# A change to a kernel

A Trainium2 kernel in Tile. Each change is traced through the code before it is run; then its result is given, and at the end why.

## The inputs

From the reference program:

~~~python
D_MODEL = 1024
BATCH = 1
SEQ = 2048
DEPTH = 1
EPS = 1e-6
NEG_INF = -1e30
A_HEADS = 8
A_HEAD_DIM = 64
A_WIDTH = A_HEADS * A_HEAD_DIM
DILATED_PATTERNS = ((128, 1), (512, 4), (2048, 16))
A_BLOCK = 64
REL_BUCKETS = 32
REL_MAX_DISTANCE = 1024
B_HEADS = 8
B_Q_LORA = 256
B_KV_LORA = 128
B_QK_NOPE = 64
B_QK_ROPE = 32
B_V_DIM = 64
B_WIDTH = B_HEADS * B_V_DIM
ROPE_THETA = 10000.0
B_Q_BLOCK = 128
MIX_WIDTH = A_WIDTH + B_WIDTH
IN_PROJ_WIDTH = 3 * A_WIDTH + B_Q_LORA + B_KV_LORA + B_QK_ROPE
N_GROUPS = 4
EXPERTS_PER_GROUP = 8
N_EXPERTS = N_GROUPS * EXPERTS_PER_GROUP
TOP_K_IN_GROUP = 2
EXPERT_FF = 256
MOE_BLOCK = 128
kernel_name = "hymba_dilated_mla_hmoe_encoder"
_drawn_inputs = setup_inputs
def setup_inputs(seed: int = 0) -> dict:
    key = jax.random.key(seed)
    ks = jax.random.split(key, 24)
    f32 = jnp.float32
    nrm = lambda k, shape, fan_in: jax.random.normal(k, shape, f32) * (fan_in ** -0.5)
    gain = lambda k, shape: 1.0 + 0.02 * jax.random.normal(k, shape, f32)
    return {
        "x": jax.random.normal(ks[0], (BATCH, SEQ, D_MODEL), f32),
        "g_attn_norm": gain(ks[1], (DEPTH, D_MODEL)),
        "w_in": nrm(ks[2], (DEPTH, D_MODEL, IN_PROJ_WIDTH), D_MODEL),
        "rel_bias": 0.5 * jax.random.normal(ks[3], (REL_BUCKETS, A_HEADS), f32),
        "g_q_latent": gain(ks[4], (DEPTH, B_Q_LORA)),
        "w_q_up": nrm(ks[5], (DEPTH, B_Q_LORA, B_HEADS * (B_QK_NOPE + B_QK_ROPE)), B_Q_LORA),
        "g_kv_latent": gain(ks[6], (DEPTH, B_KV_LORA)),
        "w_kv_up": nrm(ks[7], (DEPTH, B_KV_LORA, B_HEADS * (B_QK_NOPE + B_V_DIM)), B_KV_LORA),
        "g_out_a": gain(ks[8], (DEPTH, A_WIDTH)),
        "g_out_b": gain(ks[9], (DEPTH, B_WIDTH)),
        "w_out": nrm(ks[10], (DEPTH, MIX_WIDTH, D_MODEL), MIX_WIDTH),
        "g_ffn_norm": gain(ks[11], (DEPTH, D_MODEL)),
        "w_router_group": nrm(ks[12], (DEPTH, D_MODEL, N_GROUPS), D_MODEL),
        "b_router_group": 0.01 * jax.random.normal(ks[13], (DEPTH, N_GROUPS), f32),
        "w_router_expert": nrm(ks[14], (DEPTH, D_MODEL, N_EXPERTS), D_MODEL),
        "b_router_expert": 0.01 * jax.random.normal(ks[15], (DEPTH, N_EXPERTS), f32),
        "w_gate": nrm(ks[16], (DEPTH, N_EXPERTS, D_MODEL, EXPERT_FF), D_MODEL),
        "w_up": nrm(ks[17], (DEPTH, N_EXPERTS, D_MODEL, EXPERT_FF), D_MODEL),
        "w_down": nrm(ks[18], (DEPTH, N_EXPERTS, EXPERT_FF, D_MODEL), EXPERT_FF),
        "g_final": gain(ks[19], (D_MODEL,)),
    }
def setup_inputs(seed=0):
    import zlib
    import numpy as np
    out = dict(_drawn_inputs(seed))
    spreads = {}
    factors = {'g_q_latent': 3.161,
     'g_out_a': 3.303,
     'g_out_b': 3.027,
     'g_ffn_norm': 2.773,
     'b_router_group': 5.816,
     'b_router_expert': 6.113,
     'g_final': 2.838}
    for name, (base, spread) in spreads.items():
        noise = np.random.default_rng([zlib.crc32(name.encode()), seed]).standard_normal(out[name].shape)
        drawn = base * np.exp(spread * noise) if base else spread * noise
        out[name] = __import__('jax').numpy.asarray(drawn.astype(out[name].dtype))
    for name, factor in factors.items():
        out[name] = (out[name] * factor).astype(out[name].dtype)
    return out
~~~

## The kernel

This version passes the check below. Parts that the changes do not touch are left out, as marked.

~~~python
import math
from contextlib import ExitStack
from itertools import chain
import numpy as np
import concourse.bass as bass
import concourse.tile as tile
from concourse import mybir
from concourse.ap import dram_disjoint_views
from concourse.masks import make_identity
F32 = mybir.dt.float32
F32R = mybir.dt.float32r
F16 = mybir.dt.float16
BF16 = mybir.dt.bfloat16
I32 = mybir.dt.int32
AF = mybir.ActivationFunctionType
ALU = mybir.AluOpType
AX = mybir.AxisListType
PSUM = bass.MemoryType.PSUM
S, D = 2048, 1024
NT = 16
# ... lines 21 to 28 left out
class K:
    def __init__(self, tc, io, dram):
        self.tc, self.nc, self.io, self.dram = tc, tc.nc, io, dram
    def rsqrt(self, pool, out, ss, n, inv_n, name):
# ... lines 33 to 36 left out
        yi = y.bitcast(I32)
        nc.vector.tensor_single_scalar(t[:, 3].bitcast(I32), v.bitcast(I32), 1, op=ALU.logical_shift_right)
        nc.vector.tensor_scalar(yi, t[:, 3].bitcast(I32), -1.0, 1597463007.0, op0=ALU.mult, op1=ALU.add)
        nc.vector.tensor_scalar(v, v, -0.5, None, op0=ALU.mult)
        for it in range(3):
            dst = out if it == 2 else y
            if n == 1:
                nc.vector.tensor_scalar(a, y, y, v, op0=ALU.mult, op1=ALU.mult)
                nc.vector.tensor_scalar(dst, a, 1.5, y, op0=ALU.add, op1=ALU.mult)
            else:
                nc.vector.tensor_mul(a, y, y)
                nc.vector.tensor_mul(a, a, v)
                nc.vector.scalar_tensor_tensor(dst, a, 1.5, y, op0=ALU.add, op1=ALU.mult)
    def consts(self, ctx):
        nc, tc, io = self.nc, self.tc, self.io
        self.cp = ctx.enter_context(tc.tile_pool(name="consts", bufs=1))
        self.ident = self.cp.tile([128, 128], F32, name="ident")
        make_identity(nc, self.ident)
        self.css = self.cp.tile([128, 2, NT], F32, name="css")
        self.vbs = self.cp.tile([128, 2], F32, name="vb_scale")
        self.RF = self.cp.tile([128, 68], F32, name="rf")
        self.idx = self.cp.tile([128, E], I32, name="eidx")
        self.novf = self.cp.tile([128, 1], I32, name="novf")
        self.idx2 = self.cp.tile([128, 6], I32, name="eidx2")
        self.glat = self.cp.tile([128, 3], F32, name="glat")
        self.asc = self.cp.tile([128, 4, 2], F32, name="a_scale")
        self.mam = self.cp.tile([128, 6], F32, name="mla_norms")
# ... lines 64 to 66 left out
    def phase1(self):
        nc, tc, io, dr = self.nc, self.tc, self.io, self.dram
        x = io["x"][0].rearrange("(i c) d -> c i d", c=NT)
        w_in = io["w_in"][0].rearrange("(j p) n -> p j n", p=128)
        with ExitStack() as ctx:
            hp = ctx.enter_context(tc.tile_pool(name="hT", bufs=1))
            c3 = ExitStack()
# ... lines 74 to 86 stand in the diff
                for c0, w in cols:
                    nc.sync.dma_start(t.rearrange("p (j n) -> p j n", j=8)[:, :, n:n + w], w_in[:, :, c0:c0 + w])
                    n += w
                return t
            PASS = ((0, 0), (0, 1), (1, 0))
            wp = ctx.enter_context(tc.tile_pool(name="p1w", bufs=1))
            pt = ctx.enter_context(tc.tile_pool(name="p1pt", bufs=2, space=PSUM))
            pm = ctx.enter_context(tc.tile_pool(name="p1pm", bufs=4, space=PSUM))
            c1, c4 = ExitStack(), ExitStack()
            cev = c4.enter_context(tc.tile_pool(name="p1cev", bufs=2, side="right"))
            xp = c1.enter_context(tc.tile_pool(name="p1x", bufs=2))
            xts, xns = {}, {}
            def load_x(c):
                xts[c] = xp.tile([128, D], F32, name="x")
                nc.sync.dma_start(xts[c], x[c])
# ... lines 102 to 108 stand in the diff
            for h in range(2):
                r = rawp.tile([128, 2048], F32, name="raw")
                rv = r[:, :1664].rearrange("p (j n) -> p j n", j=4)
                nc.sync.dma_start(rv, w_in[:, 4 * h:4 * h + 4, 1536:1952])
                wraw.append(rv)
            load_x(1)
            nc.scalar.dma_start(rope, io["rope"])
            def norm_x(c):
                xn = xns[c] = xp.tile([128, D], F32, name="xn", bufs=3)
                ss = sm.tile([128, 2], F32, name="ss")
                nc.scalar.activation(xn, xts[c], AF.Square, accum_out=ss[:, 0:1])
                self.rsqrt(sm, ss[:, 1:2], ss[:, 0:1], 1, 1.0 / D, "rs")
                return ss[:, 1:2]
            def scale_x(c, rs):
                nc.vector.scalar_tensor_tensor(xns[c], xts[c], rs, gb, op0=ALU.mult, op1=ALU.mult)
                if c + 2 < NT:
                    load_x(c + 2)
            def stage_a(c):
                scale_x(c, norm_x(c))
            def stage_b(c):
                xn = xns.pop(c)
                for q in range(2):
                    ps = pt.tile([128, 4, 128], F32, name="pT")
# ... lines 132 to 139 stand in the diff
                for a, b in ((0, 0), (1, 0), (0, 1)):
                    for j in range(8):
                        nc.tensor.matmul(ps[:, :416], hT[a][:, j, c * 128:c * 128 + 128], wcv[b][:, j],
# ... lines 143 to 152 stand in the diff
                    nc.gpsimd.tensor_mul(t[:, i], u, v)
                nc.gpsimd.tensor_sub(x1, t[:, 0], t[:, 1])
# ... lines 155 to 165 stand in the diff
            stage_a(1)
            rs = norm_x(2)
            stage_c(0)
            stage_b(1)
            scale_x(2, rs)
            jobs = [("v", g) for g in range(2)] + [("qk", g) for g in range(4)]
            raws = {}
            ws = {}
            sps = {}
            def fetch(i):
                kind, g = jobs[i]
                raws[i] = load_raw([(1024 + 256 * g, 256)] if kind == "v" else
                                   [(128 * g, 128), (512 + 128 * g, 128)])
# ... lines 179 to 209 stand in the diff
                nc.vector.memset(am[:, 1:2], 0.0)
                jk = qkp.tile([128, 2048], BF16, name="qk_junk", bufs=1)
# ... lines 212 to 232 stand in the diff
                if c in (2, 4, 5, 6):
                    next(vb, None)
                if c == 8:
                    fetch(0)
                    fetch(1)
                if c == NT - 1:
                    c1.close()
                    qkp = ctx.enter_context(tc.tile_pool(name="p1qk", bufs=2))
                    sps["pool"] = c3.enter_context(tc.tile_pool(name="p1split", bufs=1))
# ... lines 242 to 245 left out
            css2 = self.css.rearrange("p a c -> p (a c)")
            nc.vector.tensor_scalar(self.css[:, 0], self.css[:, 0], 0.5, None, op0=ALU.mult)
            self.rsqrt(sm, css2, css2, 2 * NT, 1.0 / 128, "rq")
            vts = [ev.tile([128, 4, VW], F16, name=f"v_sb{i}", bufs=1) for i in range(2)]
            for t in vts:
                nc.vector.memset(t, 1.0)
            for i, (kind, g) in enumerate(jobs):
                w = ws.pop(i)
                if i == 2:
                    vc = self.v_copies()
                if i == len(jobs) - 1:
                    c3.close()
# ... lines 258 to 265 stand in the diff
                if kind == "v":
                    for c in range(NT):
                        ps = pm.tile([128, 512], F32, name="pm")
                        n = 0
                        for a, b in PASS:
                            for j in range(8):
# ... lines 272 to 283 stand in the diff
                            vt.rearrange("p h n -> p (h n)"))
                else:
                    for hh in range(2):
                        for n4 in range(4):
                            ps = pm.tile([128, 512], F32, name="pm")
                            n = 0
                            for a, b in PASS:
                                for j in range(8):
                                    nc.tensor.matmul(ps, w[b][:, j, hh * 128:hh * 128 + 128],
                                                     hT[a][:, j, n4 * 512:n4 * 512 + 512],
                                                     start=(n == 0), stop=(n == 23))
# ... lines 295 to 303 stand in the diff
                            for t in range(2):
                                nc.sync.dma_start(dr["qk"][2 * g + hh, t, :, n4 * 512:n4 * 512 + 512], qs[t])
    def pow2_scale(self, sm, psp, am, k, scale, inv_dram=None, inv=None, low=1e-30):
        nc = self.nc
        m = sm.tile([128, 8], F32, name="p2")
        ps = psp.tile([128, 4, 128], F32, name="pT")
# ... lines 310 to 330 stand in the diff
        va, v1, v1e, v4, v4e = (dr[n] for n in ("va", "v1", "v1e", "v4", "v4e"))
        for c in range(0, 16, 4):
            nc.sync.dma_start(AP(v1, 8 * c * R, [[8 * R, 4], [128 * R, 15], [1, 8 * R]]),
                              AP(va, (128 * c + 4) * R, [[128 * R, 4], [8 * R, 15], [1, 8 * R]]))
            yield
# ... lines 336 to 349 left out
    def vb_scale(self, pool, psp, sm):
# ... lines 351 to 355 left out
        am = self.cp.tile([128, 4], F32, name="vbmax")
        nc.vector.memset(am[:, 1:2], 0.0)
        yield
        nc.scalar.activation(j.rearrange("p (h n) -> p h n", h=8), w.rearrange("p (h n) -> p h n", h=8)[:, :, 64:128],
                             AF.Square, accum_out=am[:, 0:1])
        nc.vector.tensor_reduce(am[:, 2:3], g, axis=AX.X, op=ALU.max, apply_absolute_value=True)
        yield
        yield from self.pow2_scale(sm, psp, am, 128.0, self.vbs[:, 0:1], None, self.vbs[:, 1:2])
    def bias_tables(self, pool, hi, psp):
        nc, io, dr = self.nc, self.io, self.dram
        a = pool.tile([128, 2048], F32, name="raw")
        b = pool.tile([128, 2048], F32, name="raw")
        cols = {"oh1": (0, 713), "oh4": (720, 672), "oh16": (1400, 256)}
        for n, (c, w) in cols.items():
            nc.sync.dma_start(a[:33, c:c + w], io[n])
        rb = a[:33, 1700:1708]
        nc.vector.memset(rb, -1e30)
        nc.sync.dma_start(a[:32, 1700:1708], io["rel_bias"])
        yield
        oh = [hi[:33, i] for i in range(3)]
        for o, (c, w) in zip(oh, cols.values()):
            nc.vector.tensor_copy(o[:, 0:w], a[:33, c:c + w])
        rbh, rbl = hi[:33, 3, 0:8], hi[:33, 3, 16:24]
        nc.vector.tensor_copy(rbh, rb)
        nc.vector.tensor_sub(rbl, rb, rbh)
        yield
        def table(src, n, dst):
            ps = psp.tile([128, 512], F32, name="pT")
            nc.tensor.matmul(ps[:8, :n], rbh, src, start=True, stop=False)
            nc.tensor.matmul(ps[:8, :n], rbl, src, start=False, stop=True)
            nc.vector.tensor_copy(dst, ps[:8, :n])
        o1 = oh[0][:, 0:736].rearrange("p (d j) -> p d j", j=23)
        for y in range(8):
            sl = b[:8, (y % 4) * 496:(y % 4) * 496 + 496]
            table(o1[:, 0:31, 7 - y:23 - y], 496, sl)
            nc.sync.dma_start(AP(dr["t1"], y * 496, [[8 * 496, 8], [1, 496]]), sl)
            if y % 2:
                yield
        v4 = b[:8, 0:672]
        for d0, d1 in ((0, 4), (4, 7)):
            table(oh[1][:, d0 * 96:d1 * 96], (d1 - d0) * 96, v4[:, d0 * 96:d1 * 96])
        for aa in range(4):
            src = v4[:, (3 - aa) * 96:(7 - aa) * 96]
            nc.sync.dma_start(AP(dr["r4"], aa * 3072, [[384, 8], [1, 384]]), src)
        yield
        v16 = b[:8, 992:1248]
        table(oh[2][:, 0:256], 256, v16)
        nc.sync.dma_start(AP(dr["r16"], 0, [[256, 8], [1, 256]]), v16)
# ... lines 404 to 414 left out
    def pre4(self, step):
        nc, io = self.nc, self.io
        f = lambda t: t[:, 0:1536].rearrange("p (k n) -> p k n", k=2)
        if step == 0:
            self.wq = [f(self.pre2.tile([128, S], F32R, name=n)) for n in ("wq_hi", "wq_lo")]
            self.wqraw = f(self.pre2.tile([128, S], F32, name="wq_raw"))
# ... lines 421 to 423 left out
        else:
            k = step - 1
            g = self.glat[:, k:k + 1]
            nc.scalar.activation(self.wq[1][:, k], self.wqraw[:, k], AF.Square, scale=g, accum_out=self.mam[:, k:k + 1])
            nc.scalar.activation(self.wq[0][:, k], self.wqraw[:, k], AF.Copy, scale=g)
            nc.vector.scalar_tensor_tensor(self.wq[1][:, k], self.wqraw[:, k], g, self.wq[0][:, k],
                                           op0=ALU.mult, op1=ALU.subtract)
    def pre_b(self, step):
# ... lines 432 to 435 left out
        else:
            t = self.pre.tile([128, 8, 256], F32, name="t1").rearrange("p h n -> p (h n)")
            self.cs = t[:, 0:512].rearrange("p (a t n) -> p a t n", a=2, t=NT)
            nc.sync.dma_start(self.cs, io["rope"])
            t = self.pre2.tile([128, S], F32, name="wq_raw")
# ... lines 441 to 443 left out
    def load_qk(self, h, pool):
        nc, dr = self.nc, self.dram
        QA = self.Qs[h, 16] = pool.tile([128, S], F16, name="QA16")
        for t in range(2):
            nc.sync.dma_start(QA[64 * t:64 * t + 64], dr["qk"][h, t, 0:64])
        self.Ks[h] = [pool.tile([128, S], F16, name=n) for n in ("KA", "KB")]
# ... lines 450 to 452 left out
    def phase3(self):
        nc, tc, io, dr = self.nc, self.tc, self.io, self.dram
        self.pre2 = self.c_pre.enter_context(tc.tile_pool(name="p3pre2", bufs=1, side="right"))
        with ExitStack() as ctx:
            q1 = ctx.enter_context(tc.tile_pool(name="p3q", bufs=1))
            wk = ctx.enter_context(tc.tile_pool(name="p3w", bufs=3))
# ... lines 459 to 464 left out
            Qs, Ks, vs = self.Qs, self.Ks, {}
            def perm_q(h, pat, r):
                if r == 0:
                    Qs[h, pat] = q1.tile([128, S], F16, name=f"QA{pat}", bufs=1)
                Q, src = Qs[h, pat], Qs[h, 16]
                if pat == 1:
                    nc.scalar.activation(Q.rearrange("p (t c y) -> p t c y", c=16, y=8)[:, 4 * r:4 * r + 4],
                                         src.rearrange("p (c t y) -> p t c y", c=16, y=8)[:, 4 * r:4 * r + 4], AF.Copy)
                else:
                    nc.scalar.activation(
                        Q.rearrange("p (r t a y) -> p r t a y", r=4, t=4, a=4)[:, r],
                        src.rearrange("p (a r t y) -> p r t a y", a=4, r=4, t=4)[:, r], AF.Copy)
            def load_v(p):
                R = 8 * VW
                t = vp.tile([128, 63, 2, VW], F16, name="v")
                f = t.rearrange("p b h n -> p b (h n)")
                def ld(np_, b0, nb, src):
                    nc.sync.dma_start(f[:np_, b0:b0 + nb], AP(src, p * 2 * VW, [[R, np_], [np_ * R, nb], [1, 2 * VW]]))
                vs[p] = t
# ... lines 484 to 507 left out
            next(vl)
            next(vl)
# ... lines 510 to 512 left out
            list(vl)
# ... lines 514 to 517 left out
            SLOT = {(pat, w): n for pat in (16, 4, 1) for n, w in enumerate(w for p, ws in units if p == pat for w in ws)}
# ... lines 519 to 557 left out
            def qk(s):
                h, pat, ws = seq[s]
                Q = Qs[h, pat]
                KA, KB = Ks[h]
                ps = psS.tile([128, 512], F32, name="S")
                o = 0
                for w in ws:
                    _, nx, na, _ = geom(pat, w)
# ... lines 566 to 570 left out
                state[s] = {"S": ps, "n": o}
            def soft1(s):
# ... lines 573 to 578 left out
                for w in ws:
                    x0, nx, na, nh = geom(pat, w)
                    n = na * nx
                    tb = tab[:, h]
                    out, in0 = sb[:, o:o + n], d["S"][:, o:o + n]
                    if nh == 1:
                        tb = tb[:, ::-1]
                    elif pat == 4:
                        tb = tb.rearrange("p (a x) -> p a x", a=na)[:, :, ::-1][:, :, x0:x0 + nx]
                    else:
                        tb = tb.rearrange("p (a x) -> p a x", a=na)[:, :, x0:x0 + nx]
                    if nh == 2:
                        out, in0 = (t.rearrange("p (a x) -> p a x", a=na) for t in (out, in0))
                    nc.vector.tensor_tensor_reduce(
                        out, in0, tb, scale=-1.0, scalar=1e38, op0=ALU.add, op1=ALU.min,
                        accum_out=res[:, SLOT[pat, w], 65:66])
                    o += n
                d["sb"] = sb
            def soft2(s):
# ... lines 598 to 603 left out
                _, nx, na, nh = geom(pat, ws[0])
# ... lines 605 to 610 left out
                for i in range(nw):
                    dst = pp[:, i * n:i * n + n].rearrange("p (h a x) -> p h a x", h=2, a=na)
                    src = sb[:, i * n:i * n + n].rearrange("p (a h x) -> p h a x", h=2, a=na)
                    nc.gpsimd.tensor_sub(dst, src, res[:, s0 + i, 65:66, None, None].to_broadcast([128, 2, na, nx // 2]))
            def soft3(s):
                pp, n = state[s]["P"], state[s]["n"]
                nc.scalar.activation(pp[:, 0:n], pp[:, 0:n], AF.Exp, scale=self.asc[:, seq[s][0] // 2, 1:2])
            def trans(s):
# ... lines 619 to 621 left out
                hi = wk.tile([128, 4, 128], F16, name="phi", bufs=4)
                lo = wk.tile([128, 4, 128], F16, name="plo", bufs=4)
# ... lines 624 to 633 left out
                for _, i, _, nk in blocks:
# ... lines 635 to 638 left out
                for b0, b1, nk in runs:
                    nc.scalar.activation(hi[:nk, b0:b1], ps[:nk, b0:b1], AF.Copy)
                d["T"] = (hi, lo, blocks, runs, ps)
            def low(s):
                hi, lo, _, runs, ps = state[s]["T"]
                for b0, b1, nk in runs:
                    nc.vector.tensor_sub(lo[:nk, b0:b1], ps[:nk, b0:b1], hi[:nk, b0:b1])
            def pv(s):
                h, pat, ws = seq[s]
                d = state.pop(s)
                hi, lo, blocks = d["T"][:3]
                vt = vs[h // 2]
                u = s % U
                g0, g1 = next(g for g in GROUPS if g[0] <= u < g[1])
# ... lines 653 to 657 left out
                for wi, w in enumerate(ws):
                    bl = [x for x in blocks if x[0] == w]
                    o = ps[:, w0 + wi]
                    for n, (_, b, vb, nk) in enumerate(bl):
                        last = n == len(bl) - 1
                        V = vt[:nk, vb, h % 2]
                        nc.tensor.matmul(o, hi[:nk, b], V[:, 0:65], start=(n == 0), stop=False)
                        nc.tensor.matmul(o[:, 0:64], hi[:nk, b], V[:, 65:129], start=False, stop=False)
                        nc.tensor.matmul(o, lo[:nk, b], V[:, 0:65], start=False, stop=last)
                if u == g1 - 1:
                    idx = SLOT[pat, units[g0][1][0]]
                    nc.scalar.activation(results(h, pat)[:, idx:idx + nw, 0:65], ps[:, :nw], AF.Copy)
# ... lines 670 to 672 left out
            for s in range(NS + 5):
                if s < NS:
# ... lines 675 to 687 left out
                    if u == 5 and h % 2 == 0 and h // 2 + 1 < 4:
                        list(load_v(h // 2 + 1))
# ... lines 690 to 701 left out
                if 0 <= s - 4 < NS:
                    low(s - 4)
                if 0 <= s - 5 < NS:
                    pv(s - 5)
# ... lines 706 to 708 left out
    def qk_scales(self, sm, psp):
        nc = self.nc
        V = nc.vector
        t = sm.tile([128, 16], F32, name="qks", bufs=1)
        ps = psp.tile([128, 4, 128], F32, name="pT")
        nc.tensor.matmul(ps[:, 0, 0:6], self.ones, self.mam, start=True, stop=True)
        V.tensor_copy(t[:, 0:6], ps[:, 0, 0:6])
        g = self.mam[:, 5:6]
# ... lines 717 to 723 left out
        V.tensor_scalar(t[:, 8:10], t[:, 6:8], 16.0, 1e30, op0=ALU.max, op1=ALU.min)
        ti = t.bitcast(I32)
        V.tensor_scalar(ti[:, 8:10], ti[:, 8:10], 1, None, op0=ALU.logical_shift_right)
        V.tensor_scalar(ti[:, 8:10], ti[:, 8:10], float(127 << 22), None, op0=ALU.add)
        V.tensor_single_scalar(ti[:, 10:12], ti[:, 8:10], 0x7F800000, op=ALU.bitwise_and)
        V.tensor_scalar(self.mls.bitcast(I32)[:, 0:2], ti[:, 10:12], -1.0, float((127 + 14 + 127) << 23),
                        op0=ALU.mult, op1=ALU.add)
        V.tensor_scalar(ti[:, 12:14], ti[:, 10:12], -float(14 << 23), None, op0=ALU.add)
# ... lines 732 to 734 left out
    def mla(self):
# ... lines 736 to 738 left out
        with ExitStack() as ctx:
            self.open5()
            pq = ctx.enter_context(tc.tile_pool(name="p4q", bufs=1))
            pp = ctx.enter_context(tc.tile_pool(name="p4", bufs=1))
            names = ("Kh", "Kl", "Qh", "Ql")
            half = [self.slot(i, F16) for i in range(2)]
            QK = [{n: half[i // 2][:, S * (i % 2):S * (i % 2) + S] for i, n in enumerate(names)},
                  {n: pq.tile([128, S], F16, name=n) for n in names}]
            sq, sk, es, l64 = (self.mls[:, i:i + 1] for i in range(4))
# ... lines 748 to 750 left out
            VB = pp.tile([128, NT, 8, VW], F16, name="VB")
            vsc, vinv = self.vbs[:, 0:1], self.vbs[:, 1:2]
            sm = self.sm4 = ctx.enter_context(tc.tile_pool(name="p4sm", bufs=2))
            with ExitStack() as c2:
                self.mla_prep(c2, PASS, VB, ckvT, wkv, QK, vsc)
            self.c_pre.close()
            wk = ctx.enter_context(tc.tile_pool(name="p4w", bufs=3))
# ... lines 758 to 768 left out
            def prep(h, i):
                d = QK[h % 2]
                n4 = i // 2
                sl = slice(512 * n4, 512 * n4 + 512)
                ps = psX.tile([128, 512], F32, name="X")
# ... lines 774 to 777 left out
                else:
                    for j in range(4):
                        nc.tensor.transpose(ps[0:96, 128 * j:128 * j + 128], qraw[h][:, 4 * n4 + j], self.ident)
                    self.put_q(d, ps, sl)
            def maxpass(m, i):
# ... lines 783 to 791 left out
                nc.vector.tensor_reduce(part[m][:, qt, kc:kc + 1], ps, axis=AX.X, op=ALU.max)
                if kc == 3:
                    nc.vector.tensor_reduce(mz[m % 2][:, qt, 96:97], part[m][:, qt], axis=AX.X, op=ALU.max)
            def mrow(m):
                h, n = divmod(m, 4)
                ps = psX.tile([128, 512], F32, name="X")
# ... lines 798 to 802 left out
            def scores(s, j):
# ... lines 804 to 807 left out
                if j == 0:
                    state[s] = (psS.tile([128, 2, 512], F32, name="S"),)
# ... lines 810 to 815 left out
                if j == 1:
                    hi = wk.tile([128, 2, 512], F16, name="hi", bufs=4)
                    p32 = wk.tile([128, 2, 512], F32, name="p32")
                    lo = wk.tile([128, 2, 512], F16, name="lo", bufs=4)
# ... lines 820 to 822 left out
            def lows(s):
                hi, lo, p32 = state[s]
                nc.vector.tensor_sub(lo[:, :, 0:LV], p32[:, :, 0:LV], hi[:, :, 0:LV])
                nc.gpsimd.tensor_sub(lo[:, :, LV:512], p32[:, :, LV:512], hi[:, :, LV:512])
            def pv(s):
                m, kp = divmod(s, 8)
                h, n = divmod(m, 4)
                hi, lo, _ = state.pop(s)
# ... lines 831 to 896 left out
    def put_q(self, d, ps, sl):
        nc, sq = self.nc, self.mls[0:96, 0:1]
        nc.scalar.activation(d["Qh"][0:96, sl], ps[0:96], AF.Copy, scale=sq)
        nc.vector.scalar_tensor_tensor(d["Ql"][0:96, sl], ps[0:96], sq, d["Qh"][0:96, sl], op0=ALU.mult, op1=ALU.subtract)
    def mla_prep(self, ctx, PASS, VB, ckvT, wkv, QK, vsc):
        nc, tc, io, dr = self.nc, self.tc, self.io, self.dram
        wk = ctx.enter_context(tc.tile_pool(name="p2w", bufs=2))
        pt = ctx.enter_context(tc.tile_pool(name="p2t", bufs=2, space=PSUM))
        pq = ctx.enter_context(tc.tile_pool(name="p2q", bufs=2, space=PSUM))
        pv = ctx.enter_context(tc.tile_pool(name="p2v", bufs=1, space=PSUM))
# ... lines 907 to 912 left out
        raw2, cs, gkv = self.raw2, self.cs, self.glat[:, 2:3]
# ... lines 914 to 949 left out
            v = pv.tile([128, 8, 64], F32, name="pv")
# ... lines 951 to 966 left out
        def krows(n4):
# ... lines 968 to 971 left out
            src = ps[64:96].rearrange("p a b -> p (a b)")
# ... lines 973 to 987 left out
                qss["ps"] = px.tile([128, 4, 128], F32, name="xq")
# ... lines 989 to 1032 left out
    def ahead5(self, t):
        nc, tc, io, dr = self.nc, self.tc, self.io, self.dram
        wsrc = io["w_out"][0].rearrange("(a p j) n -> a p j n", a=2, p=128)
        hi, lo = self.wo
# ... lines 1037 to 1066 left out
        if t >= -30:
            m1, m2, m3, sq = self.merge1, self.merge2, self.merge3, self.squares
# ... lines 1069 to 1090 left out
    def funcs5(self):
# ... lines 1092 to 1098 left out
        wk = self.c5n.enter_context(tc.tile_pool(name="p5n", bufs=1, side="right"))
        sm = self.c5n.enter_context(tc.tile_pool(name="p5ns", bufs=3, side="right"))
# ... lines 1101 to 1114 left out
        def newton(ss, inv_n, pool, name, last=False):
# ... lines 1116 to 1124 left out
            for it in range(3):
                dst = o if it == 2 else y
# ... lines 1127 to 1172 left out
        def scale(c):
# ... lines 1174 to 1185 left out
        self.merge1, self.merge2, self.merge3, self.scale = merge1, merge2, merge3, scale
    def phase5(self):
# ... lines 1188 to 1198 left out
        sm = self.sm5 = self.c6.enter_context(tc.tile_pool(name="p5s", bufs=2))
        pr = self.c6.enter_context(tc.tile_pool(name="p5r", bufs=1, space=PSUM, side="right"))
        pgA = self.pgA = self.c6.enter_context(tc.tile_pool(name="p6g", bufs=1, space=PSUM, side="right"))
        with ExitStack() as ctx:
            ctx.push(self.c5n)
            wk = ctx.enter_context(tc.tile_pool(name="p5w", bufs=2))
            w2 = ctx.enter_context(tc.tile_pool(name="p5x", bufs=2))
# ... lines 1206 to 1208 left out
            pt = cps.enter_context(tc.tile_pool(name="p5t", bufs=2, space=PSUM))
# ... lines 1210 to 1212 left out
            merge1, merge2, merge3, scale = self.merge1, self.merge2, self.merge3, self.scale
# ... lines 1214 to 1249 left out
                    nc.vector.tensor_add(x1, d["pt"].rearrange("p a b -> p (a b)"), x1)
                else:
                    n = slice(512 * half, 512 * half + 512)
                    nc.vector.tensor_add(x1[:, n], d["ps"][half], x1[:, n])
                if half != 0:
                    nc.sync.dma_start(dr["x1"][128 * c:128 * c + 128], x1)
            def square(c, half=None):
# ... lines 1257 to 1261 left out
                if half is None:
                    nc.scalar.activation(d["h2"].rearrange("p a b -> p (a b)"), d["x1"], AF.Square,
                                         accum_out=d["ssx"][:, 0:1])
                else:
                    nc.scalar.activation(d["ps"][half], d["x1"][:, 512 * half:512 * half + 512], AF.Square,
                                         accum_out=d["ssx"][:, half:half + 1])
# ... lines 1268 to 1279 left out
            def trans2(c, qs=(0, 1)):
                x1 = st[c]["x1"].rearrange("t (j q) -> t j q", j=8)
                single = c >= NT - 2
                if (c % 2 == 0 or single) and qs[0] == 0:
                    st["hT"] = [w2.tile([128, 8, 256], F32R, name=f"hT{i}", bufs=1) for i in range(1 if single else 2)]
                for q in qs:
# ... lines 1286 to 1291 left out
                    hi, lo = st["hT"]
# ... lines 1293 to 1295 left out
            def logits1(c, lg):
                hT = st.pop("hT")[0].bitcast(F32)
# ... lines 1298 to 1309 left out
            def logits(c):
                hi, lo = st.pop("hT")
# ... lines 1312 to 1328 left out
            def route(g):
                t0, N = GROUPS[g]
                L = LG.pop(g)[:, 0:N]
                V, T = nc.vector, sm.tile([128, 12, 4], F32, name="rt1", bufs=2)
                W = sm.tile([128, 6, 1 if N == 1 else 4, 32], F32, name=f"rt2_{N == 1:d}", bufs=1)[:, :, 0:N]
# ... lines 1334 to 1460 left out
            def choose():
# ... lines 1462 to 1464 left out
                W = sm.tile([128, 2, 32], F32, name="cho", bufs=1)
# ... lines 1466 to 1480 left out
            def bump():
# ... lines 1482 to 1484 left out
                W = sm.tile([128, 2, 32], F32, name="cho", bufs=1)[:, 0]
# ... lines 1486 to 1489 left out
            def finish():
# ... lines 1491 to 1494 left out
                W = sm.tile([128, 6, 1, 32], F32, name="rt2_1", bufs=1)[:, :, 0]
# ... lines 1496 to 1539 left out
                X, Y, Z2 = W[:, 0], W[:, 1], W[:, 2]
# ... lines 1541 to 1620 left out
            def half_split(e, i, w, eng):
                m, half = divmod(i, 2)
                src = stages.pop((e, i))
                if m < 2:
                    hi, lo = (w[0][2 * b + half][:, :, m] for b in range(2))
                    src = src.rearrange("p (j n) -> p j n", j=4)
                else:
                    hi, lo = (t[:, half] for t in w[1])
# ... lines 1629 to 1734 left out
            for _ in logits1(n - 1, pgA.tile([128, 512], F32, name="bank")[:, 0:36]):
# ... lines 1736 to 1782 left out
            self.pp = [self.c0.enter_context(tc.tile_pool(name="p6" + name, bufs=bufs, space=PSUM))
# ... lines 1784 to 1802 left out
            hT = self.trans_h(t2(1), [t2(2)])
# ... lines 1804 to 1827 left out
        ps = self.pp[3].tile([128, 2, 128], F32, name="ph")
# ... lines 1829 to 1837 left out
        ps = self.pp[1].tile([128, 2, 512], F32, name="pd")
# ... lines 1839 to 1847 left out
    def moe(self):
# ... lines 1849 to 1852 left out
        with c0:
            rp = c1.enter_context(tc.tile_pool(name="p6r", bufs=2, side="right"))
            wk = c0.enter_context(tc.tile_pool(name="p6w", bufs=2))
            sm = c0.enter_context(tc.tile_pool(name="p6m", bufs=4))
            one = c0.enter_context(tc.tile_pool(name="p6o", bufs=1))
            pgB, _, pt, _ = self.pp
# ... lines 1859 to 1868 left out
            def split_piece(raw, dst, i, eng=nc.vector):
                m, half = divmod(i, 2)
                src = raw[m][:, 1024 * half:1024 * half + 1024]
                if m < 2:
                    hi, lo = (dst[0][2 * b + half][:, :, m] for b in range(2))
                    src = src.rearrange("p (j n) -> p j n", j=4)
                else:
                    hi, lo = (t[:, half] for t in dst[1])
# ... lines 1877 to 1906 left out
            def trans_h(h, parts=2):
                hT = [wk.tile([128, 2, 128], F32R, name=f"hT{i}") for i in range(parts)]
# ... lines 1909 to 2022 left out
    def final(self):
        nc, tc, io, dr = self.nc, self.tc, self.io, self.dram
        out = io["out"][0].rearrange("(i c) d -> c i d", c=NT)
        with ExitStack() as ctx:
            wk = ctx.enter_context(tc.tile_pool(name="p7w", bufs=NT))
# ... lines 2028 to 2077 left out
    inv = np.float32(10000.0) ** (-(np.arange(16, dtype=np.float32) / np.float32(16)))
# ... lines 2079 to 2133 left out
~~~

## The check

Each version is built for the chip and then run in the instruction-level simulator with its race detector on. The run must end, and the outputs must be finite and agree with the reference within bounds. A version can fail by a data race, a semaphore race, a deadlock, NaN or inf, wrong values, a read of memory that it has not written, or a refusal by the build. The simulator fills memory that was never written with NaN and refuses most reads of bytes that still belong to an earlier tile. Tile gives a tile its slot at its first write; tiles of one tag take their slots in the order in which the code first writes them, while other ready work may be reordered; a deadlock over slots is found when the kernel is built.

## Change 1, to the kernel above

~~~diff
--- before.py
+++ after.py
@@ -74,13 +74,19 @@
             rawp = c3.enter_context(tc.tile_pool(name="p1raw", bufs=2, side="right"))
             sm = ctx.enter_context(tc.tile_pool(name="p1sm", bufs=2))
             ev = ctx.enter_context(tc.tile_pool(name="p1ev", bufs=2))
-            hT = [hp.tile([128, 8, S], F32R, name="hT_hi"), hp.tile([128, 8, S], F32R, name="hT_lo")]
+            hT = [hp.tile([128, 8, S], F16, name="hT_hi"), hp.tile([128, 8, S], F16, name="hT_lo")]
+            xs = hp.tile([128, 2], F32, name="hscale")
+            wsc = [hp.tile([128, 3], F32, name=f"wscale{i}") for i in range(3)]
             sq = [hp.tile([128, 2], F32, name=f"qkscale{i}") for i in range(2)]
             gmax = hp.tile([128, 1], F32, name="gmax")
             vsc = hp.tile([128, 1], F32, name="va_scale")
-            def split(hi, lo, src):
-                nc.scalar.activation(hi, src, AF.Copy)
-                nc.vector.tensor_sub(lo, src, hi)
+            def split(hi, lo, src, sc):
+                nc.scalar.activation(hi, src, AF.Copy, scale=sc)
+                nc.vector.scalar_tensor_tensor(lo, src, sc, hi, op0=ALU.mult, op1=ALU.subtract)
+            def weight_scale(am, w, out):
+                nc.vector.memset(am[:, 2:3], 1.0)
+                yield from self.pow2_scale(sm, pt, am, 1.0, w[:, 0:1], None, w[:, 1:2])
+                nc.vector.tensor_scalar(w[:, 2:3], w[:, 1:2], xs[:, 1:2], out, op0=ALU.mult, op1=ALU.mult)
             def load_raw(cols):
                 t = rawp.tile([128, 2048], F32, name="raw")
                 n = 0
@@ -102,7 +108,7 @@
             load_x(0)
             gb = xp.tile([128, D], F32, name="g_attn", bufs=1)
             nc.scalar.dma_start(gb, AP(io["g_attn_norm"], 0, [[0, 128], [1, D]]))
-            wc = [wp.tile([128, 8 * 416], F32R, name="wc_hi"), wp.tile([128, 8 * 416], F32R, name="wc_lo")]
+            wc = [wp.tile([128, 8 * 416], F16, name="wc_hi"), wp.tile([128, 8 * 416], F16, name="wc_lo")]
             wcv = [t.rearrange("p (j n) -> p j n", j=8) for t in wc]
             rope = cev.tile([128, 2, NT, 16], F32, name="rope", bufs=1)
             wraw = []
@@ -132,8 +138,7 @@
                     for j in range(4):
                         nc.tensor.transpose(ps[:, j], xn[:, (4 * q + j) * 128:(4 * q + j + 1) * 128], self.ident)
                     sl = (slice(None), slice(4 * q, 4 * q + 4), slice(c * 128, c * 128 + 128))
-                    nc.scalar.activation(hT[0][sl], ps, AF.Copy)
-                    nc.vector.tensor_sub(hT[1][sl], ps, hT[0][sl])
+                    split(hT[0][sl], hT[1][sl], ps, xs[:, 0:1])
             def stage_c(c):
                 ps = pm.tile([128, 512], F32, name="pm")
                 n = 0
@@ -143,10 +148,11 @@
                                          start=(n == 0), stop=(n == 23))
                         n += 1
                 cj = cev.tile([128, 256], BF16, name="c_junk")
-                nc.scalar.activation(cj, ps[:, 0:256], AF.Square, accum_out=self.css[:, 0, c:c + 1])
-                nc.scalar.activation(cj[:, 0:128], ps[:, 256:384], AF.Square, accum_out=self.css[:, 1, c:c + 1])
+                o = wsc[2][:, 2:3]
+                nc.scalar.activation(cj, ps[:, 0:256], AF.Square, scale=o, accum_out=self.css[:, 0, c:c + 1])
+                nc.scalar.activation(cj[:, 0:128], ps[:, 256:384], AF.Square, scale=o, accum_out=self.css[:, 1, c:c + 1])
                 cs = cev.tile([128, 416], F32, name="c_sb")
-                nc.scalar.activation(cs, ps[:, :416], AF.Copy)
+                nc.scalar.activation(cs, ps[:, :416], AF.Copy, scale=o)
                 t = cev.tile([128, 4, 16], F32, name="c_rope")
                 x1, x2, co, si = cs[:, 384:400], cs[:, 400:416], rope[:, 0, c], rope[:, 1, c]
                 for i, (u, v) in enumerate(((x1, co), (x2, si), (x1, si), (x2, co))):
@@ -155,11 +161,19 @@
                 nc.gpsimd.tensor_add(x2, t[:, 2], t[:, 3])
                 nc.sync.dma_start(dr["c"][c], cs)
             def split_c(h):
-                split(wcv[0][:, 4 * h:4 * h + 4], wcv[1][:, 4 * h:4 * h + 4], wraw[h])
+                split(wcv[0][:, 4 * h:4 * h + 4], wcv[1][:, 4 * h:4 * h + 4], wraw[h], wsc[2][:, 0:1])
                 cj = cev.tile([128, 256], BF16, name="c_junk")
                 nc.scalar.activation(cj[:, 0:128].rearrange("p (j n) -> p j n", j=4), wraw[h][:, :, 384:416], AF.Square,
                                      accum_out=self.mam[:, 3 + h:4 + h])
+            am = sm.tile([128, 4], F32, name="vmax")
+            nc.vector.tensor_reduce(am[:, 2:3], gb, axis=AX.X, op=ALU.max, apply_absolute_value=True)
+            nc.vector.tensor_copy(gmax, am[:, 2:3])
+            self.pow2(sm.tile([128, 8], F32, name="p2"), gmax, gmax, float(D), xs[:, 0:1], xs[:, 1:2])
             stage_a(0)
+            am = sm.tile([128, 4], F32, name="vmax")
+            for h in range(2):
+                nc.scalar.activation(wcv[h][:, 0:4], wraw[h], AF.Square, accum_out=am[:, h:h + 1])
+            list(weight_scale(am, wsc[2], 1.0))
             split_c(0)
             stage_b(0)
             split_c(1)
@@ -179,31 +193,34 @@
             def split_job(i):
                 if i % 2 == 0:
                     if 0 not in sps:
-                        sps[0] = [sps["pool"].tile([128, 2048], F32R, name="w_hi"),
-                                  sps["pool"].tile([128, 2048], F32R, name="w_lo")]
+                        sps[0] = [sps["pool"].tile([128, 2048], F16, name="w_hi"),
+                                  sps["pool"].tile([128, 2048], F16, name="w_lo")]
                     w = sps[0]
                 else:
                     w = [t[:, :2048] for t in wc]
                 kind, g = jobs[i]
                 r = raws.pop(i)
+                sc = wsc[0 if kind == "v" else g % 2 + 1][:, 0:1]
                 if kind == "v":
-                    split(w[0], w[1], r)
+                    split(w[0], w[1], r, sc)
                 else:
                     for q in range(2):
                         src = r.rearrange("p (j q h n) -> p j q h n", j=8, q=2, h=2)[:, :, q]
                         dst = [t.rearrange("p (j h q n) -> p j h q n", j=8, h=2, q=2)[:, :, :, q] for t in w]
-                        split(dst[0], dst[1], src)
+                        split(dst[0], dst[1], src, sc)
                 ws[i] = [t.rearrange("p (j n) -> p j n", j=8) for t in w]
             def vscale():
                 am = sm.tile([128, 4], F32, name="vmax")
                 for i in range(2):
                     nc.scalar.activation(hT[0][:, :, 1792:], raws[i].rearrange("p (j n) -> p j n", j=8), AF.Square, accum_out=am[:, i:i + 1])
                     yield
-                nc.vector.tensor_reduce(am[:, 2:3], gb, axis=AX.X, op=ALU.max, apply_absolute_value=True)
-                nc.vector.tensor_copy(gmax, am[:, 2:3])
-                nc.vector.tensor_copy(self.mam[:, 5:6], am[:, 2:3])
+                nc.vector.tensor_copy(am[:, 2:3], gmax)
+                nc.vector.tensor_copy(self.mam[:, 5:6], gmax)
                 yield
                 yield from self.pow2_scale(sm, pt, am, float(D), vsc, dr["va_inv"])
+                a2 = sm.tile([128, 4], F32, name="vmax")
+                nc.vector.tensor_copy(a2[:, 0:2], am[:, 0:2])
+                yield from weight_scale(a2, wsc[0], vsc)
             def qkscale(i):
                 g = jobs[i][1]
                 am = sm.tile([128, 4], F32, name="vmax")
@@ -212,21 +229,24 @@
                 nc.scalar.activation(jk, raws[i], AF.Square, accum_out=am[:, 0:1])
                 nc.vector.tensor_copy(am[:, 2:3], gmax)
                 s2 = sq[g % 2]
+                a2 = sm.tile([128, 4], F32, name="vmax")
+                nc.vector.tensor_copy(a2[:, 0:2], am[:, 0:2])
                 yield from self.pow2_scale(sm, pt, am, float(D), s2[:, 0:1], None, s2[:, 1:2], low=16.0)
+                yield from weight_scale(a2, wsc[g % 2 + 1], s2[:, 0:1])
                 a = self.asc[:, g]
                 nc.vector.tensor_scalar(a[:, 0:1], s2[:, 0:1], s2[:, 0:1], 8.0, op0=ALU.mult, op1=ALU.mult)
                 nc.vector.tensor_scalar(a[:, 1:2], s2[:, 1:2], s2[:, 1:2], -0.125, op0=ALU.mult, op1=ALU.mult)
                 yield
             vs = vscale()
             tb = c1.enter_context(tc.tile_pool(name="p1tb", bufs=2, space=PSUM))
-            tables = self.bias_tables(rawp, hT[0][:, :, 1280:2048], tb)
+            tables = self.bias_tables(rawp, xp.tile([128, 4, 768], F32R, name="onehot", bufs=1), tb)
             vb = self.vb_scale(rawp, pt, sm)
             for c in range(NT):
                 if 0 < c < NT - 1:
                     stage_b(c + 1)
                 if c + 3 < NT:
                     stage_a(c + 3)
-                if c in (10, 11, 12, 13, 14):
+                if c >= 9:
                     next(vs, None)
                 if c in (0, 2, 3, 4, 5, 6, 7, 8):
                     next(tables, None)
@@ -258,8 +278,8 @@
                     self.pre3()
                 if i + 1 < len(jobs):
                     if jobs[i + 1][0] == "qk":
-                        qs_steps = qkscale(i + 1)
-                        next(qs_steps)
+                        for _ in qkscale(i + 1):
+                            pass
                     split_job(i + 1)
                 if i + 2 < len(jobs):
                     fetch(i + 2)
@@ -272,12 +292,10 @@
                                 nc.tensor.matmul(ps[:, :256], hT[a][:, j, c * 128:c * 128 + 128], w[b][:, j],
                                                  start=(n == 0), stop=(n == 23))
                                 n += 1
-                        if i == 1 and c in (4, 8):
-                            next(qs_steps, None)
                         vt = vts[c % 2]
                         pv = ps[:, :256].rearrange("p (h n) -> p h n", h=4)
-                        nc.scalar.activation(vt[:, :, 0:64], pv, AF.Copy, scale=vsc)
-                        nc.vector.scalar_tensor_tensor(vt[:, :, 65:129], pv, vsc, vt[:, :, 0:64],
+                        nc.scalar.activation(vt[:, :, 0:64], pv, AF.Copy, scale=wsc[0][:, 2:3])
+                        nc.vector.scalar_tensor_tensor(vt[:, :, 65:129], pv, wsc[0][:, 2:3], vt[:, :, 0:64],
                                                        op0=ALU.mult, op1=ALU.subtract)
                         nc.sync.dma_start(
                             AP(dr["va"], (c * 128 * 8 + 4 * g) * VW, [[8 * VW, 128], [1, 4 * VW]]),
@@ -295,9 +313,7 @@
                                     n += 1
                             if i >= 3 or n4 % 2:
                                 next(vc, None)
-                            if hh == 0 and n4 in (1, 3):
-                                next(qs_steps, None)
-                            s2 = sq[g % 2][:, 0:1]
+                            s2 = wsc[g % 2 + 1][:, 2:3]
                             qs = [qkp.tile([128, 512], F16, name=f"qk_sb{t}") for t in range(2)]
                             nc.scalar.activation(qs[0], ps, AF.Copy, scale=s2)
                             nc.vector.scalar_tensor_tensor(qs[1], ps, s2, qs[0], op0=ALU.mult, op1=ALU.subtract)
@@ -310,21 +326,22 @@
         nc.tensor.matmul(ps[:, 0, 0:2], self.ones, am[:, 0:2], start=True, stop=True)
         yield
         nc.vector.tensor_copy(m[:, 4:6], ps[:, 0, 0:2])
-        nc.vector.tensor_add(m[:, 0:1], m[:, 4:5], m[:, 5:6])
+        nc.vector.tensor_add(m[:, 7:8], m[:, 4:5], m[:, 5:6])
         nc.vector.tensor_mul(m[:, 6:7], am[:, 2:3], am[:, 2:3])
-        nc.vector.scalar_tensor_tensor(m[:, 0:1], m[:, 0:1], k, m[:, 6:7], op0=ALU.mult, op1=ALU.mult)
-        nc.vector.tensor_scalar(m[:, 1:2], m[:, 0:1], low, 1e30, op0=ALU.max, op1=ALU.min)
-        mi = m.bitcast(I32)
-        nc.vector.tensor_scalar(mi[:, 1:2], mi[:, 1:2], 1, None, op0=ALU.logical_shift_right)
-        nc.vector.tensor_scalar(mi[:, 1:2], mi[:, 1:2], float(127 << 22), None, op0=ALU.add)
-        nc.vector.tensor_single_scalar(mi[:, 2:3], mi[:, 1:2], 0x7F800000, op=ALU.bitwise_and)
-        nc.vector.tensor_scalar(scale.bitcast(I32), mi[:, 2:3], -1.0, float((127 + 14 + 127) << 23),
-                                op0=ALU.mult, op1=ALU.add)
-        dst = mi[:, 3:4] if inv is None else inv.bitcast(I32)
-        nc.vector.tensor_scalar(dst, mi[:, 2:3], -float(14 << 23), None, op0=ALU.add)
+        self.pow2(m, m[:, 7:8], m[:, 6:7], k, scale, inv, low)
         if inv_dram is not None:
             nc.sync.dma_start(inv_dram, m[:, 3:4])
         yield
+    def pow2(self, m, u, v, k, scale, inv, low=1e-30):
+        V = self.nc.vector
+        V.scalar_tensor_tensor(m[:, 0:1], u, k, v, op0=ALU.mult, op1=ALU.mult)
+        V.tensor_scalar(m[:, 1:2], m[:, 0:1], low, 1e30, op0=ALU.max, op1=ALU.min)
+        mi = m.bitcast(I32)
+        V.tensor_scalar(mi[:, 1:2], mi[:, 1:2], 1, None, op0=ALU.logical_shift_right)
+        V.tensor_scalar(mi[:, 1:2], mi[:, 1:2], float(127 << 22), None, op0=ALU.add)
+        V.tensor_single_scalar(mi[:, 2:3], mi[:, 1:2], 0x7F800000, op=ALU.bitwise_and)
+        V.tensor_scalar(scale.bitcast(I32), mi[:, 2:3], -1.0, float((127 + 14 + 127) << 23), op0=ALU.mult, op1=ALU.add)
+        V.tensor_scalar(mi[:, 3:4] if inv is None else inv.bitcast(I32), mi[:, 2:3], -float(14 << 23), None, op0=ALU.add)
     def v_copies(self):
         nc, dr = self.nc, self.dram
         R = 8 * VW
~~~

### Trace

1. Hunks in order.
- Hunk 1: `hT` goes F32R to F16; new `xs` [128,2] and three `wsc` [128,3] in pool `hT`; `split` takes a scale; new generator `weight_scale`.
- Hunk 2: `wc` goes to F16.
- Hunk 3: `stage_b` evacuates `pT` through `split` with `xs[:, 0:1]`.
- Hunk 4: `stage_c` evacuates with `wsc[2][:, 2:3]`.
- Hunk 5: `split_c` scaled; preamble computes `gmax`, `xs`, then `wsc[2]`; extra `vmax` and `p2` tiles from `sm`.
- Hunk 6: `sps` tiles F16; `split_job` scaled; `vscale` extended by `weight_scale(a2, wsc[0], vsc)`.
- Hunk 7: `qkscale` extended; one-hot tables move to an `xp` tile; `vs` advanced for `c >= 9`.
- Hunk 8: `qkscale` is run to exhaustion before `split_job(i + 1)`.
- Hunks 9 and 10: V and QK evacuations scale by `wsc[...][:, 2:3]`.
- Hunk 11: `pow2` is split out of `pow2_scale`.

2. Does the F16 range hold? `pow2` halves the exponent of the bound, masks to a power of two with exponent E, and writes scale exponent 268 − E, that is 2^14/2^(E−127). For x the bound is `gmax`·32, about 34, so E−127 is about 5 and scale about 2^9. A row after normalisation cannot exceed its bound, so the scaled value stays below about 2^15 to 2^15.5, under 65504. For the 416-column weight the Frobenius norm is about 20, scale 2^10, elements around 32. The lo part is near 2^-6, well above the F16 subnormal step. Three passes of hi/lo products give about 22 bits, and the sum is FP32 in PSUM. Range and precision hold.

3. Are the operands legal? `scalar_tensor_tensor(lo, src, sc, hi, ...)` has a PSUM `src` only in `stage_b`, with `hi` in SBUF: one PSUM tensor input, as the Trainium skill's PSUM page requires. `tensor_scalar(w[:, 2:3], w[:, 1:2], xs[:, 1:2], out, ...)` takes either two F32 pointer scalars or one pointer and an immediate; two pointers share a dtype. Matmul operands are F16 on both sides. No fault here.

4. The preamble. `gb` arrives by DMA, `tensor_reduce` writes `am[:, 2:3]`, `gmax` is copied, and `self.pow2(...)` writes `xs[:, 0:1]` and `xs[:, 1:2]`; column m[:, 0:1] is written before being read. Then two Squares write `am[:, 0:1]`, `am[:, 1:2]` with junk into `wcv[h][:, 0:4]`, [128,4,416] on both sides; `split_c(0)` overwrites the junk later and Tile orders that. `list(weight_scale(am, wsc[2], 1.0))` exhausts the generator, so all three columns of `wsc[2]` are written before `split_c` and `stage_c(0)`. `self.ones` is created in lines not shown; it is not guessed at.

5. Could `vmax`, two slots, jam? Preamble: tile 1 is last read by the copy to `gmax`, tile 2 by `weight_scale`. `vscale` holds `am` and `a2` together, two slots; `a2` is written after both earlier tiles are finished with. In `qkscale` again `am` and `a2`, with the earlier pair's reads already emitted. `p2` has at most one or two tiles live. No cycle appears.

6. The one-hot tile is [128,4,768] F32R, 12 KiB per partition, against 64 KiB saved in `hT` alone. Widest view read is `oh[0][:, 0:736]`, largest index read 30·23+22 = 712, written up to 712. `rbh` and `rbl` lie in plane 3. The tables end at c = 8, before `c1.close()` at c = 15. This holds.

7. How many advances does `vscale` need? Its yields: one after each Square (1, 2); one after `nc.vector.tensor_copy(self.mam[:, 5:6], gmax)` (3). `pow2_scale` has two, one after the matmul and one as its last statement: (4, 5). Then `yield from weight_scale(a2, wsc[0], vsc)` enters `pow2_scale` again: (6, 7). Only after yield 7 is resumed does `nc.vector.tensor_scalar(w[:, 2:3], w[:, 1:2], xs[:, 1:2], out, ...)` run. That takes an eighth `next`.

8. How many does the loop give? `if c >= 9: next(vs, None)` runs for c = 9, 10, 11, 12, 13, 14, 15: seven. By trip: c = 9 Square 0 (raws come from `fetch` at c = 8), c = 10 Square 1, c = 11 the copies, c = 12 matmul, c = 13 `vsc`, c = 14 second matmul, c = 15 `wsc[0][:, 0:1]` and `wsc[0][:, 1:2]`, stopping at yield 7. In the old code, five advances ended at yield 5, after which nothing remained, so no drain was needed there. The new code has a statement behind its last yield.

9. Is the generator drained elsewhere? `vs` is named in the printed lines only at its creation and at that `next`. Old lines 242 to 245, four lines, are left out and unchanged by the diff; whether they touch `vs` cannot be read. On the printed lines, `wsc[0][:, 2:3]` is never written. `split_job(0)` still works, since it reads only column 0.

10. Who reads that column? For both "v" jobs: `nc.scalar.activation(vt[:, :, 0:64], pv, AF.Copy, scale=wsc[0][:, 2:3])` and the `scalar_tensor_tensor` after it. `wsc[0]` has its slot from the write of column 0, so the read lands in its own bytes, never written. Pool `hT` is opened at the start of phase 1, so these bytes hold the simulator's NaN fill. Were the read let through, V would become NaN and go on into `dr["va"]`.

11. The other sites: `qkscale` is exhausted by `for _ in qkscale(i + 1)`, so `wsc[1]` and `wsc[2]` have column 2. Job parity: g = 1 overwrites `wsc[2]` after all `stage_c` calls; g = 2 rewrites `wsc[1]` during job g = 1. The removed `next(qs_steps)` calls leave no reader behind.

12. Weighing: the one fault is the missing eighth advance of `vscale`. It does not depend on schedule, and is met at the first V evacuation: a scale operand never written. It shows as a read of unwritten memory. The forecast is failure under G, with E as the near alternative.

Verdict before the run: it reads memory that it has not written, or goes out of bounds (chance of passing: 10 in 100).

### Result

The version read memory that it had not written, or went out of bounds.

~~~text
RuntimeError: Attempt to read data for sbuf tensor wscale0_112 (id: 21) accessed memory that's uninitialized
~~~

## Trying a fix

Steps 7 to 10 found this fault: `wscale0_112` in the message is `wsc[0]`, whose column 2 still waits behind yield 7 of `vscale`. The repair must resume that generator once more before the V jobs; the `c == NT - 1` block does so after the seventh advance.

~~~diff
--- before.py
+++ after.py
@@ -257,4 +257,5 @@
                     fetch(1)
                 if c == NT - 1:
+                    list(vs)
                     c1.close()
                     qkp = ctx.enter_context(tc.tile_pool(name="p1qk", bufs=2))
~~~

At c = 15 the seventh `next` has written columns 0 and 1 of `wsc[0]`; `list(vs)` then emits only the `tensor_scalar` that writes column 2 from `xs` and `vsc`, both already written. It adds no tile and touches no pool that `c1` closes. The qk generators are already exhausted. What remains is a second fault that the first hid: an F16 scale error or a value out of bounds later, judged unlikely from the ranges. Chance of passing: 85 in 100.

The patched version passed the check.

The run confirms that one more resumption supplies the missing scale and that the results hold in the simulator; the patched version was not run on a chip. The patch cures the fault and gives up no part of the change. The forecast's "The qk generators are already exhausted" is false at c = 15: each `qkscale` is created and exhausted later, in the jobs loop. Draining there, before job 0's evacuations, would likely serve too.

## Why change 1 failed

The rule comes from the code and the message: a statement after a generator's last `yield` runs only if the generator is resumed once more, and the simulator refuses most reads of unwritten SBUF, that of this scale operand included. Before the change the V evacuation read `vsc`, which is written before the fifth `yield`, so five calls were enough. A chip would be harmed too: by the code, no instruction writes the V scale, so V would be multiplied by whatever those bytes held (not run).

The trace in hindsight. Steps 7 and 8 decided it, and step 10 followed the missing write to its reader. Step 2's "E−127 is about 5 and scale about 2^9" stands: `gmax`·32, with the largest gain near 1.07, is about 34, which lies between 2^5 and 2^6. Step 4 rested on the unprinted creation of `self.ones`, and step 9 on four left-out lines that might have advanced `vs`; the failing run shows that they did not get the column written, and the patched version passed with one drain added.

To carry over. When statements are added behind the last `yield` of a generator that is advanced by a fixed number of `next` calls, count yields plus one against the calls, and check that the last statement runs before its result is read.
